# A change to a kernel

A Trainium2 kernel in Tile for eight cores. Each change is traced through the code before it is run; then its result is given, and at the end why.

## The inputs

From the reference program:

~~~python
D_MODEL = 2048
BATCH = 1
SEQ = 512
DEPTH = 1
MIX_WIDTH = D_MODEL
FOURIER_HEAD_DIM = 128
FOURIER_HEADS = (MIX_WIDTH // 2) // FOURIER_HEAD_DIM
FOURIER_WIDTH = FOURIER_HEADS * FOURIER_HEAD_DIM
GMLP_HEAD_DIM = 128
GMLP_HEADS = (MIX_WIDTH - FOURIER_WIDTH) // GMLP_HEAD_DIM
GMLP_WIDTH = GMLP_HEADS * GMLP_HEAD_DIM
CHUNK = 128
IN_WIDTH = FOURIER_WIDTH + 2 * GMLP_WIDTH
D_FF = (-(-8 * D_MODEL // (3 * 256))) * 256
EPS = 1e-6
kernel_name = "hybrid_fnet_gmlp_encoder_block"
_drawn_inputs = setup_float32
def setup_float32(seed: int = 0) -> dict:
    key = jax.random.key(0)
    ks = jax.random.split(key, 16)
    f32 = jnp.float32
    L = DEPTH
    x = jax.random.normal(ks[0], (BATCH, SEQ, D_MODEL), f32)
    norm_mix = 1.0 + 0.02 * jax.random.normal(ks[1], (L, D_MODEL), f32)
    w_in = jax.random.normal(ks[2], (L, D_MODEL, IN_WIDTH), f32) * D_MODEL ** -0.5
    w_fourier = jax.random.normal(ks[3], (L, FOURIER_HEADS, FOURIER_HEAD_DIM, FOURIER_HEAD_DIM), f32) * FOURIER_HEAD_DIM ** -0.5
    sgu_norm = 1.0 + 0.02 * jax.random.normal(ks[4], (L, GMLP_WIDTH), f32)
    w_spatial = jax.random.normal(ks[5], (L, GMLP_HEADS, CHUNK, CHUNK), f32) * CHUNK ** -0.5
    b_spatial = 1.0 + 0.02 * jax.random.normal(ks[6], (L, GMLP_HEADS, CHUNK), f32)
    w_out = jax.random.normal(ks[7], (L, MIX_WIDTH, D_MODEL), f32) * MIX_WIDTH ** -0.5
    norm_ffn = 1.0 + 0.02 * jax.random.normal(ks[8], (L, D_MODEL), f32)
    w_gate = jax.random.normal(ks[9], (L, D_MODEL, D_FF), f32) * D_MODEL ** -0.5
    w_up = jax.random.normal(ks[10], (L, D_MODEL, D_FF), f32) * D_MODEL ** -0.5
    w_down = jax.random.normal(ks[11], (L, D_FF, D_MODEL), f32) * D_FF ** -0.5
    norm_final = 1.0 + 0.02 * jax.random.normal(ks[12], (D_MODEL,), f32)
    return {"x": x, "norm_mix": norm_mix, "w_in": w_in, "w_fourier": w_fourier,
            "sgu_norm": sgu_norm, "w_spatial": w_spatial, "b_spatial": b_spatial,
            "w_out": w_out, "norm_ffn": norm_ffn, "w_gate": w_gate, "w_up": w_up,
            "w_down": w_down, "norm_final": norm_final}
def setup_float32(seed=0):
    import zlib
    import numpy as np
    out = dict(_drawn_inputs(seed))
    spreads = {}
    factors = {'norm_mix': 3.354,
     'sgu_norm': 24.09,
     'b_spatial': 22.946,
     'norm_ffn': 13.978,
     'norm_final': 8.474}
    for name, (base, spread) in spreads.items():
        noise = np.random.default_rng([zlib.crc32(name.encode()), seed]).standard_normal(out[name].shape)
        drawn = base * np.exp(spread * noise) if base else spread * noise
        out[name] = __import__('jax').numpy.asarray(drawn.astype(out[name].dtype))
    for name, factor in factors.items():
        out[name] = (out[name] * factor).astype(out[name].dtype)
    return out
def setup_inputs():
    return {k: jnp.asarray(v).astype(jnp.bfloat16) for k, v in setup_float32(0).items()}
~~~

## The kernel

This version passes the check below.

~~~python
import numpy as np
import ml_dtypes
import concourse.bass as bass
from concourse import mybir
from concourse.replica_groups import get_hbm_peer
BF = mybir.dt.bfloat16
F32 = mybir.dt.float32
I32 = mybir.dt.int32
AF = mybir.ActivationFunctionType
ALU = mybir.AluOpType
ET = mybir.EngineType
ALL = ("core_a", "core_b", "hbm")
COLS = ("hbm", "core_a", "core_b")
GROUPS = [list(range(8))]
D = 2048
EPS = 1e-6
HS = 257
def input_shard_spec():
    return {
        "x": (None, None, "hbm"),
        "w_in": (None, "hbm", None),
        "norm_mix": (None, "hbm"),
        "w_fourier": (None, ALL, None, None),
        "sgu_norm": (None, ALL),
        "w_spatial": (None, ALL, None, None),
        "b_spatial": (None, ALL, None),
        "w_out": (None, None, COLS),
        "w_gate": (None, None, ALL),
        "w_up": (None, None, ALL),
        "w_down": (None, None, COLS),
        "norm_ffn": (None, COLS),
        "norm_final": (COLS,),
    }
def kernel(tc, ins, outs):
    nc = tc.nc
    out = outs[0]
    x = ins["x"]
    w_in = ins["w_in"]
    kk = [np.concatenate([[256], np.arange(0, 256, 4)]), np.arange(2, 256, 4), np.concatenate([np.arange(1, 256, 4), np.arange(3, 256, 4)])]
    sign = np.where(kk[2] % 4 == 1, -1.0, 1.0)[None, :]
    co, si = ([f(2.0 * np.pi * ((np.arange(128)[:, None] * k[None, :]) % 512) / 512.0) for k in kk] for f in (np.cos, np.sin))
    cs_np = np.concatenate([co[0], si[0], co[1], si[1], co[2], sign * si[2], si[2], -sign * co[2]], axis=1)
    d = np.arange(128)
    ang = 2.0 * np.pi * ((d[:, None] * d[None, :]) % 128) / 128.0
    dft_np = np.concatenate([np.cos(ang), np.sin(ang), cs_np], axis=1).astype(ml_dtypes.bfloat16)
    dft_d = nc.inline_tensor(dft_np, name="dft")
    NDFT = dft_np.shape[1]
    with (
        tc.tile_pool(name="const", bufs=1) as cp,
        tc.tile_pool(name="ps", bufs=1, space=bass.MemoryType.PSUM) as pp,
    ):
        dft = cp.tile([128, NDFT], BF, name="dft")
        ch = dft[:, 0:256]
        ident_t = cp.tile([128, 128], BF, name="ident_t")
        ident = ident_t[:]
        gains = cp.tile([8, 128], BF, name="gains")
        gffn = cp.tile([2, 128], BF, name="gffn")
        gF = cp.tile([128, 2], F32, name="gF")
        gT = cp.tile([128, 8], F32, name="gT")
        wf = cp.tile([128, 128], BF, name="wf")
        wsp = cp.tile([128, 128], BF, name="wsp")
        wspT = cp.tile([128, 128], BF, name="wspT")
        chwf = cp.tile([128, 384], BF, name="chwf")
        b_bc = cp.tile([128, 128], BF, name="b_bc")
        g_sgu_b = cp.tile([128, 1], BF, name="g_sgu_b")
        g_sgu = cp.tile([128, 1], F32, name="g_sgu")
        gfin = cp.tile([128, 256], BF, name="gfin")
        ones = cp.tile([128, 128], BF, name="ones")
        warm = cp.tile([128, 512], BF, name="warm")
        wj = cp.tile([128, 4], F32, name="wj")
        nhalf = cp.tile([128, 4], F32, name="nhalf")
        epst = cp.tile([128, 1], F32, name="epst")
        wgu = cp.tile([128, 16, 1408], BF, name="wgu")
        wd = cp.tile([128, 5, 8, 256], BF, name="wd")
        wdh = cp.tile([128, 4, 256], BF, name="wdh")
        x2a = [cp.tile([128, 8, 512], BF, name=f"x2a{c}") for c in range(2)]
        x2own = [cp.tile([128, 512], BF, name=f"x2own{c}") for c in range(2)]
        ssx_all = cp.tile([128, 8, 4], F32, name="ssx_all")
        ss2_all = cp.tile([128, 8, 4], F32, name="ss2_all")
        sq2 = [cp.tile([128, 512], BF, name=f"sq2{c}") for c in range(2)]
        ss2own = cp.tile([128, 4], F32, name="ss2own")
        ssv_all = cp.tile([128, 8, 4], F32, name="ssv_all")
        ssv = cp.tile([128, 4], F32, name="ssv")
        rstd_bc = cp.tile([128, 512], F32, name="rstd_bc")
        rstd2_bc = cp.tile([128, 512], F32, name="rstd2_bc")
        def bank(i, shape=(128, 512), dtype=F32, name=None):
            return pp.tile(list(shape), dtype, tag=f"b{i}", name=name or f"bank{i}")
        def split_hl(hl, src):
            nc.vector.tensor_copy(hl[:, 0:4], src)
            nc.vector.tensor_tensor(out=hl[:, 4:8], in0=src, in1=hl[:, 0:4], op=ALU.subtract)
        def diag(dgi, hl, i):
            nc.vector.tensor_tensor(out=dgi[:], in0=ident.unsqueeze(1).to_broadcast([128, 4, 128]),
                                    in1=hl[:, 4 * i:4 * i + 4].unsqueeze(2).to_broadcast([128, 4, 128]), op=ALU.mult)
        def diag_bc(dst, ps, dgs, evac):
            for i in range(2):
                nc.tensor.matmul(ps[:], lhsT=ones[:], rhs=dgs[i][:].rearrange("p t q -> p (t q)"), start=(i == 0), stop=(i == 1))
            evac(dst, ps[:])
        def rsqrt_mean(dst, src, n, tmp, cols):
            nc.vector.tensor_scalar(out=tmp, in0=src, scalar1=1.0 / n, scalar2=EPS, op0=ALU.mult, op1=ALU.add)
            nc.gpsimd.tensor_tensor(out=dst, in0=tmp, in1=nhalf[:, 0:cols], op=ALU.pow)
        with tc.manual_schedule():
            nc.vector.memset(ones[:], 1.0)
            nc.vector.memset(nhalf[:], -0.5)
            nc.vector.memset(epst[:], EPS)
            nc.gpsimd.affine_select(out=ident, in_=ones[:], pattern=[[-1, 128]], compare_op=ALU.is_equal, fill=0.0, base=0, channel_multiplier=1)
            with tc.tile_pool(name="p1", bufs=1) as p1:
              mixf = p1.tile([128, 8, 512], BF, name="mixf")
              mixg = p1.tile([128, 8, 512], BF, name="mixg")
              other = {z: p1.tile([128, 512], BF, name=f"other_{z}") for z in "vua"}
              with tc.collective(
                    replica_groups=GROUPS,
                    shared_outs=[ssx_all[:], ssv_all[:], mixf[:], mixg[:], x2a[0][:], x2a[1][:]] + [o[:] for o in other.values()],
                    sems=14,
                    stream="a",
              ) as cc:
                wo = p1.tile([128, 16, 256], BF, name="wo")
                yf = p1.tile([128, 513], BF, name="yf")
                yg = p1.tile([128, 512], BF, name="yg")
                xs = p1.tile([128, 4, 1024], BF, name="xs")
                xo = p1.tile([128, 4, 256], BF, name="xo")
                xT = p1.tile([128, 8, 512], BF, name="xT")
                wz = {z: p1.tile([128, 8, 256], BF, name=f"w_{z}") for z in "vua"}
                part = {z: p1.tile([128, 2, 512], BF, name=f"part_{z}") for z in "vua"}
                rad = p1.tile([128, 4, 128], BF, name="rad")
                gev = p1.tile([128, 2, 128], BF, name="gev")
                sqj = [p1.tile([128, 256], BF, name=f"sqj{t}") for t in range(4)]
                ssx = p1.tile([128, 4], F32, name="ssx")
                sst = p1.tile([128, 4], F32, name="sst")
                rstd = p1.tile([128, 4], F32, name="rstd")
                hl = p1.tile([128, 8], BF, name="hl")
                a_sb = p1.tile([128, 4, 128], BF, name="a_sb")
                v_pre = p1.tile([128, 4, 128], F32, name="v_pre")
                v_sb = p1.tile([128, 4, 128], BF, name="v_sb")
                vn = p1.tile([128, 4, 128], BF, name="vn")
                uv_c = p1.tile([128, HS], BF, name="uv_c")
                uv_s = p1.tile([128, HS], BF, name="uv_s")
                dg = [p1.tile([128, 4, 128], BF, name=f"dg{i}") for i in range(2)]
                ut = [p1.tile([128, 256], F32, name=f"ut{b}") for b in range(2)]
                uT = p1.tile([128, 512], BF, name="uT")
                tmpv = p1.tile([128, 4], F32, name="tmpv")
                rstdv = p1.tile([128, 4], F32, name="rstdv")
                svb = p1.tile([128, 512], BF, name="svb")
                x2g = [p1.tile([128, 512], BF, name=f"x2g{c}") for c in range(2)]
                nc.scalar.dma_start(out=gains[:], in_=ins["norm_mix"][0, :].rearrange("(k p) -> k p", p=128))
                nc.scalar.activation(wj[:], nhalf[:], AF.Gelu_apprx_tanh)
                grp_a = nc.scalar.partition_id() // 2
                nc.scalar.dma_start(out=wz["a"][:, 0:4, :], in_=w_in[0].rearrange("(k p) n -> p k n", p=128)[:, 0:4, bass.ds(grp_a * 256, 256)])
                nc.scalar.dma_start(out=gffn[:], in_=ins["norm_ffn"][0, :].rearrange("(k p) -> k p", p=128))
                nc.vector.memset(warm[:], 0.0)
                wps = bank(2, name="wps")
                for i in range(5):
                    nc.tensor.matmul(wps[:], lhsT=warm[:, 0:128], rhs=warm[:], start=True, stop=True)
                wiv = w_in[0].rearrange("(k p) n -> p k n", p=128)
                xv = x[0].rearrange("(t p) d -> p t d", p=128)
                wov = ins["w_out"][0].rearrange("(k p) n -> p k n", p=128)
                wgv = ins["w_gate"][0].rearrange("(h g c p) n -> p c g h n", p=128, c=2, h=2)
                wuv = ins["w_up"][0].rearrange("(h g c p) n -> p c g h n", p=128, c=2, h=2)
                wgu_v = wgu[:].rearrange("p (c g h) n -> p c g h n", c=2, h=2)
                def load(out_, in_, gate=None):
                    dma = nc.sync.dma_start(out=out_, in_=in_)
                    if gate is not None:
                        tc.add_manual_dep(dma.ins, gate.ins.name, mybir.DependencyInfo(mybir.DependencyClass.Sync, mybir.DependencyReason.DATA), reason="load order")
                def load_wo(r0, gate=None):
                    load(wo[:, r0:r0 + 8, :], wov[:, r0:r0 + 8, :], gate)
                def load_gu(c, h, cols, src, lo, hi, gate=None):
                    load(wgu_v[:, c, :, h, cols:cols + hi - lo], src[:, c, :, h, lo:hi], gate)
                def load_first(c, h, gate=None):
                    load_gu(c, h, 640, wgv, 0, 64, gate)
                    load_gu(c, h, 0, wgv, 64, 448)
                    load_gu(c, h, 704, wuv, 0, 320)
                def load_rest(c, gate=None):
                    for h in range(2):
                        load_gu(c, h, 384, wgv, 448, 704, gate)
                        load_gu(c, h, 1024, wuv, 320, 704)
                def load_x(j):
                    nc.sync.dma_start(out=xs[:, :, j * 256:(j + 1) * 256], in_=xv[:, :, j * 256:(j + 1) * 256])
                load_x(0)
                load_x(1)
                load_x(2)
                grp = nc.sync.partition_id() // 2
                pid_v = nc.vector.partition_id()
                half_v = pid_v % 2
                grp_v = pid_v // 2
                def load_w(z, k0, n, gate=None):
                    load(wz[z][:, k0:k0 + n, :], wiv[:, k0:k0 + n, bass.ds(grp * 256 + {"a": 0, "u": 1024, "v": 2048}[z], 256)], gate)
                load_x(3)
                load_w("a", 4, 4)
                load_w("v", 0, 4)
                load_w("v", 4, 4)
                gps = bank(3, (128, 8), BF, name="gps")
                nc.tensor.transpose(gps[:], gains[:], ident_t[0:8, 0:8])
                nc.vector.tensor_copy(gT[:], gps[:])
                def send_pair(key, dst, src):
                    sem = cc.sems[key]
                    for arm in tc.SwitchCoreId([ET.Pool], n=128):
                        peer = get_hbm_peer(arm.pa)
                        cc.remote_dma(dst, src(1 - arm.logical % 2), remote_sem=sem, pid=peer.peer_pid,
                                      routing_id=peer.peer_routing_id, dma_engine_mask=peer.peer_dma_mask)
                    cc.wait_inc(sem, 16, acquire=[dst])
                def gather(dst, src, sem):
                    inc = cc.remote_dma_broadcast_einops(dst, src, remote_sem=cc.sems[sem], repeat="R p f -> S p R f")
                    cc.wait_inc(cc.sems[sem], inc, acquire=[dst])
                a_ps = [bank(i, (128, 2, 256), name="a_ps") for i in (0, 1)]
                v_ps = [bank(i, (128, 2, 256), name="v_ps") for i in (2, 3)]
                def transposes(k):
                    tp = bank(4 + k % 4, (128, 512), BF, name="tp")
                    for t in range(4):
                        nc.tensor.transpose(tp[:, t * 128:(t + 1) * 128], xs[:, t, k * 128:(k + 1) * 128], ident)
                    if k % 2 == 0:
                        nc.scalar.activation(xT[:, k, :], tp[:], AF.Copy, scale=gT[:, k:k + 1])
                    else:
                        nc.vector.tensor_scalar(out=xT[:, k, :], in0=tp[:], scalar1=gT[:, k:k + 1], scalar2=None, op0=ALU.mult)
                def mm_tok(z, ps, k):
                    for t in range(4):
                        nc.tensor.matmul(ps[t // 2][:, t % 2, :], lhsT=xT[:, k, t * 128:(t + 1) * 128], rhs=wz[z][:, k, :], start=(k == 0 and t % 2 == 0), stop=(k == 7), skip_group_check=True)
                def mm_u(b, k):
                    for e in range(2):
                        nc.tensor.matmul(u_ps[b][:, e, :], lhsT=wz["u"][:, k, e * 128:(e + 1) * 128], rhs=xT[:, k, b * 256:(b + 1) * 256], start=(k == 0 and e == 0), stop=(k == 7), skip_group_check=True)
                def evac_tok(key, z, ps):
                    pv = part[z][:].rearrange("p e (t d) -> p e t d", t=4)
                    for t in (0, 2, 1, 3):
                        src = ps[t // 2][:, t % 2, :].rearrange("p (e d) -> p e d", e=2)
                        if t < 2:
                            nc.scalar.activation(pv[:, :, t, :], src, AF.Copy, scale=rstd[:, t:t + 1])
                        else:
                            last = nc.vector.tensor_scalar(out=pv[:, :, t, :], in0=src, scalar1=rstd[:, t:t + 1], scalar2=None, op0=ALU.mult)
                    send_pair(key, other[z][:], lambda e: part[z][:, e, :])
                    return last
                def own(dst, z, lo=0, hi=512):
                    nc.vector.tensor_tensor(out=dst, in0=part[z][:, bass.ds(half_v, 1), lo:hi].rearrange("p e n -> p (e n)"), in1=other[z][:, lo:hi], op=ALU.add)
                for step in ("t0", "t1", "t2", "t3", "a0", "t4", "a1", "t5", "a2", "a3", "t6", "t7", "a4", "a5", "a6", "a7"):
                    k = int(step[1])
                    if step == "t5":
                        for t in range(4):
                            if t % 2:
                                gate = nc.scalar.activation(sqj[t][:], xs[:, t, bass.ds(grp_a * 256, 256)], AF.Square, accum_out=ssx[:, t:t + 1])
                            else:
                                own_x = xs[:, t, bass.ds(grp_v * 256, 256)]
                                nc.vector.scalar_tensor_tensor(out=sqj[t][:], in0=own_x, scalar=1.0, in1=own_x, op0=ALU.mult, op1=ALU.mult, accum_out=ssx[:, t:t + 1])
                        gather(ssx_all[:], ssx[:], 4)
                        load(dft[:], dft_d[:, :], gate)
                        nc.sync.dma_start(out=wf[:], in_=ins["w_fourier"][0, 0])
                        nc.sync.dma_start(out=wsp[:], in_=ins["w_spatial"][0, 0])
                    if step[0] == "t":
                        transposes(k)
                    else:
                        mm_tok("a", a_ps, k)
                nc.vector.tensor_copy(xo[:], xs[:, :, bass.ds(grp_v * 256, 256)])
                nc.vector.tensor_reduce(out=sst[:], in_=ssx_all[:].rearrange("p r t -> p t r"), axis=mybir.AxisListType.X, op=ALU.add)
                rsqrt_mean(rstd[:], sst[:], D, sst[:], 4)
                gate = evac_tok(0, "a", a_ps)
                load_w("u", 0, 4, gate)
                load_w("u", 4, 4)
                load_wo(0)
                nc.sync.dma_start(out=b_bc[:], in_=ins["b_spatial"][0, 0:1, :].to_broadcast([128, 128]))
                nc.sync.dma_start(out=g_sgu_b[:], in_=ins["sgu_norm"][0, :].rearrange("(p o) -> p o", o=1))
                for k in range(8):
                    mm_tok("v", v_ps, k)
                own(a_sb[:].rearrange("p t d -> p (t d)"), "a")
                nc.vector.tensor_tensor(out=rad[:, 0:2, :], in0=a_sb[:, 0:2, :], in1=a_sb[:, 2:4, :], op=ALU.add)
                nc.vector.tensor_tensor(out=rad[:, 2:4, :], in0=a_sb[:, 0:2, :], in1=a_sb[:, 2:4, :], op=ALU.subtract)
                nc.vector.tensor_tensor(out=gev[:, 0, :], in0=rad[:, 0, :], in1=rad[:, 1, :], op=ALU.add)
                nc.vector.tensor_tensor(out=gev[:, 1, :], in0=rad[:, 0, :], in1=rad[:, 1, :], op=ALU.subtract)
                split_hl(hl, rstd[:])
                diag(dg[0], hl, 0)
                gate = evac_tok(1, "v", v_ps)
                load_wo(8, gate)
                cw = bank(7, (128, 256), name="cw")
                nc.tensor.matmul(cw[:, 0:128], lhsT=ch[:, 0:128], rhs=wf[:], start=True, stop=True)
                nc.tensor.matmul(cw[:, 128:256], lhsT=ch[:, 128:256], rhs=wf[:], start=True, stop=True)
                nc.scalar.activation(chwf[:, 0:256], cw[:], AF.Copy, scale=1.0 / 256.0)
                nc.scalar.activation(chwf[:, 256:384], cw[:, 128:256], AF.Copy, scale=-1.0 / 256.0)
                psc = bank(4, (128, HS), name="psc")
                pss = bank(5, (128, HS), name="pss")
                def dft_mm(ps, i):
                    def mm(c0, n, lhsT, col, start, stop):
                        nc.tensor.matmul(ps[:, c0:c0 + n], lhsT=lhsT, rhs=dft[:, 256 + col:256 + col + n], start=start, stop=stop, skip_group_check=True)
                    mm(0, 65, gev[:, 0, :], 65 * i, True, False)
                    mm(65, 64, gev[:, 1, :], 130 + 64 * i, False, False)
                    mm(129, 128, rad[:, 2, :], 258 + 256 * i, False, False)
                    mm(129, 128, rad[:, 3, :], 386 + 256 * i, False, True)
                dft_mm(psc, 0)
                nc.scalar.copy(uv_c[:], psc[:])
                dft_mm(pss, 1)
                nc.vector.tensor_copy(uv_s[:], pss[:])
                diag(dg[1], hl, 1)
                u_ps = [bank(i, (128, 2, 256), name="u_ps") for i in (0, 1)]
                for k in range(3):
                    mm_u(0, k)
                psm = bank(7, (128, HS), name="psm")
                psp = bank(4, (128, HS), name="psp")
                nc.tensor.matmul(psm[:], lhsT=chwf[:, 0:128], rhs=uv_c[:], start=True, stop=False)
                nc.tensor.matmul(psp[:], lhsT=chwf[:, 0:128], rhs=uv_c[:], start=True, stop=False)
                nc.tensor.matmul(psm[:], lhsT=chwf[:, 256:384], rhs=uv_s[:], start=False, stop=True)
                nc.tensor.matmul(psp[:], lhsT=chwf[:, 128:256], rhs=uv_s[:], start=False, stop=True)
                by_k = "p (j lo hi) -> p hi lo j"
                of_ps = "p (hi lo j) -> p hi lo j"
                nc.scalar.copy(yf[:, 0:256].rearrange(by_k, lo=2, hi=2), psm[:, 1:257].rearrange(of_ps, lo=2, hi=2))
                nc.scalar.copy(yf[:, 512:256:-1].rearrange(by_k, lo=2, hi=2), psp[:, 1:257].rearrange(of_ps, lo=2, hi=2))
                nc.scalar.copy(yf[:, 256:257], psm[:, 0:1])
                for b in range(2):
                    own(v_pre[:, 2 * b:2 * b + 2, :].rearrange("p t d -> p (t d)"), "v", 256 * b, 256 * b + 256)
                    nc.scalar.activation(v_sb[:, 2 * b:2 * b + 2, :], v_pre[:, 2 * b:2 * b + 2, :], AF.Gelu_apprx_tanh)
                for t in range(4):
                    gate_v = nc.vector.scalar_tensor_tensor(out=sqj[t][:, 0:128], in0=v_sb[:, t, :], scalar=1.0, in1=v_sb[:, t, :], op0=ALU.mult, op1=ALU.mult, accum_out=ssv[:, t:t + 1])
                gather(ssv_all[:], ssv[:], 5)
                gather(mixf[:, :, 0:256], yf[:, 0:256], 6)
                gather(mixf[:, :, 256:512], yf[:, 256:512], 7)
                for k in range(3, 6):
                    mm_u(0, k)
                rb = bank(6, name="rb")
                diag_bc(rstd_bc[:], rb, dg, nc.scalar.copy)
                for k in range(6, 8):
                    mm_u(0, k)
                wt = bank(5, (128, 128), BF, name="wt")
                nc.tensor.transpose(wt[:], wsp[:], ident)
                nc.scalar.copy(wspT[:], wt[:])
                gfp = bank(2, (128, 2), BF, name="gfp")
                nc.tensor.transpose(gfp[:], gffn[:], ident_t[0:2, 0:2])
                nc.scalar.copy(gF[:], gfp[:])
                def u_part(b):
                    return nc.vector.tensor_tensor(out=part["u"][:, :, b * 256:b * 256 + 256], in0=u_ps[b][:],
                                                   in1=rstd_bc[:, b * 256:b * 256 + 256].unsqueeze(1).to_broadcast([128, 2, 256]), op=ALU.mult)
                u_part(0)
                nc.vector.tensor_reduce(out=tmpv[:], in_=ssv_all[:].rearrange("p r t -> p t r"), axis=mybir.AxisListType.X, op=ALU.add)
                rsqrt_mean(rstdv[:], tmpv[:], 1024, tmpv[:], 4)
                nc.vector.tensor_copy(g_sgu[:], g_sgu_b[:])
                for k in range(8):
                    mm_u(1, k)
                for t in range(4):
                    if t % 2:
                        nc.scalar.activation(vn[:, t, :], v_sb[:, t, :], AF.Copy, scale=rstdv[:, t:t + 1])
                    else:
                        nc.vector.tensor_scalar(out=vn[:, t, :], in0=v_sb[:, t, :], scalar1=rstdv[:, t:t + 1], scalar2=None, op0=ALU.mult)
                gate = u_part(1)
                send_pair(2, other["u"][:], lambda e: part["u"][:, e, :])
                load_gu(0, 0, 640, wgv, 0, 64, gate)
                load_gu(0, 0, 0, wgv, 64, 448)
                ops = {(0, 0): 2, (0, 1): 3, (1, 0): 6, (1, 1): 7}
                ops = {ch_: bank(i, (128, 256), name="ops") for ch_, i in ops.items()}
                order = [(0, 0), (0, 1), (1, 0), (1, 1)]
                def residual(c, h):
                    for t in range(2):
                        nc.tensor.matmul(ops[c, h][:, t * 128:(t + 1) * 128], lhsT=xo[:, 2 * h + t, c * 128:(c + 1) * 128], rhs=ident, start=(t == 0), stop=False, skip_group_check=True)
                def proj(c, h, mix, base, stop=False):
                    for r in range(8):
                        nc.tensor.matmul(ops[c, h][:], lhsT=wo[:, base + r, c * 128:(c + 1) * 128], rhs=mix[:, r, h * 256:h * 256 + 256], start=False, stop=(stop and r == 7), skip_group_check=True)
                for c, h in order:
                    residual(c, h)
                proj(0, 0, mixf, 0)
                proj(1, 0, mixf, 0)
                sv = bank(5, name="sv")
                for t in range(4):
                    nc.tensor.matmul(sv[:, t * 128:(t + 1) * 128], lhsT=vn[:, t, :], rhs=wspT[:], start=True, stop=True)
                for b in range(2):
                    sl = slice(b * 256, b * 256 + 256)
                    own(ut[b][:], "u", b * 256, b * 256 + 256)
                    nc.scalar.activation(uT[:, sl], ut[b][:], AF.Gelu_apprx_tanh)
                for b in range(2):
                    sl = slice(b * 256, b * 256 + 256)
                    nc.vector.scalar_tensor_tensor(
                        out=svb[:, sl].rearrange("p (n q) -> p n q", n=2), in0=sv[:, sl].rearrange("p (n q) -> p n q", n=2),
                        scalar=g_sgu[:], in1=b_bc[:].unsqueeze(1).to_broadcast([128, 2, 128]), op0=ALU.mult, op1=ALU.add)
                    gate = nc.vector.tensor_tensor(out=yg[:, sl], in0=svb[:, sl], in1=uT[:, sl], op=ALU.mult)
                    gather(mixg[:, :, sl], yg[:, sl], 8 + b)
                proj(0, 1, mixf, 0)
                proj(1, 1, mixf, 0)
                load_gu(0, 0, 704, wuv, 0, 320, gate)
                for c, h in order:
                    sl = slice(h * 256, h * 256 + 256)
                    proj(c, h, mixg, 8, stop=True)
                    gate = nc.vector.tensor_scalar(out=x2g[c][:, sl], in0=ops[c, h][:], scalar1=gF[:, c:c + 1], scalar2=None, op0=ALU.mult)
                    gather(x2a[c][:, :, sl], x2g[c][:, sl], 10 + 2 * c + h)
                    nc.scalar.activation(sq2[c][:, sl], ops[c, h][:], AF.Square)
                    nc.scalar.copy(x2own[c][:, sl], ops[c, h][:])
                    if (c, h) == (0, 0):
                        load_first(0, 1, gate)
                for h in range(2):
                    load_first(1, h, gate)
            with tc.tile_pool(name="p2", bufs=1, reuse_waits="tile") as p2:
                acth = p2.tile([64, 8, 512], BF, name="acth")
                acth2 = p2.tile([128, 4, 512], BF, name="acth2")
                acta = [p2.tile([128, 8, 512], BF, name=f"acta{b}") for b in range(5)]
                fin = [p2.tile([128, 8, 256], BF, name=f"fin{t}") for t in range(4)]
                ss2 = p2.tile([128, 4], F32, name="ss2")
                rstd2 = p2.tile([128, 4], F32, name="rstd2")
                hl2 = p2.tile([128, 8], BF, name="hl2")
                dg2 = [p2.tile([128, 4, 128], BF, name=f"dg2{i}") for i in range(2)]
                tgs = [p2.tile([128, 512], F32, name=f"tg{i}") for i in range(2)]
                sgs = [p2.tile([128, 512], BF, name=f"sg{i}") for i in range(2)]
                tus = [p2.tile([128, 512], BF, name=f"tu{i}") for i in range(2)]
                acts = [p2.tile([128, 512], BF, name=f"act{i}") for i in range(2)]
                pay = [p2.tile([128, 256], BF, name=f"pay{t}") for t in range(4)]
                fss = p2.tile([128, 4], F32, name="fss")
                fss_all = p2.tile([128, 4, 8], F32, name="fss_all")
                junk = p2.tile([128, 256], F32, name="junk")
                fs = p2.tile([128, 4], F32, name="fs")
                frs = p2.tile([128, 4], F32, name="frs")
                with tc.collective(
                    replica_groups=GROUPS,
                    shared_outs=[ss2_all[:], fss_all[:], acth[:]] + [a[:] for a in acta] + [f[:] for f in fin],
                    sems=15,
                    stream="a",
                ) as cc:
                    for c in range(2):
                        load_rest(c)
                    nc.sync.dma_start(out=gfin[:], in_=ins["norm_final"][:].rearrange("(o n) -> o n", o=1).to_broadcast([128, 256]))
                    wdv = ins["w_down"][0].rearrange("(r q) n -> q r n", q=704)
                    wdhv = ins["w_down"][0].rearrange("(r two q) n -> two q r n", two=2, q=704)
                    nc.sync.dma_start(out=wdh[0:64, :, :], in_=wdhv[0, 0:64])
                    nc.sync.dma_start(out=wdh[64:128, :, :], in_=wdhv[1, 0:64])
                    for b in range(5):
                        nc.sync.dma_start(out=wd[:, b, :, :], in_=wdv[64 + b * 128:192 + b * 128])
                    def gu_mm(ps, kind, k, start, stop, sl=slice(0, 512)):
                        if kind == "h":
                            w = wgu[:, k, 640:768]
                        else:
                            g, b = kind
                            w = wgu[:, k, g * 768 + b * 128:g * 768 + b * 128 + 128]
                        nc.tensor.matmul(ps[:, sl], lhsT=w, rhs=x2a[k // 8][:, k % 8, sl], start=start, stop=stop, skip_group_check=True)
                    def finish_h(ps):
                        nc.vector.tensor_tensor(out=tgs[0][0:64], in0=ps[0:64], in1=rstd2_bc[0:64], op=ALU.mult)
                        nc.scalar.activation(sgs[0][0:64], tgs[0][0:64], AF.Silu)
                        nc.vector.tensor_tensor(out=tus[0][0:64], in0=ps[64:128], in1=rstd2_bc[64:128], op=ALU.mult)
                        nc.vector.tensor_tensor(out=acts[0][0:64], in0=sgs[0][0:64], in1=tus[0][0:64], op=ALU.mult)
                        inc = cc.remote_dma_broadcast_einops(acth[:], acts[0][0:64], remote_sem=cc.sems[0], repeat="R p f -> S p R f")
                        cc.wait_inc(cc.sems[0], inc, acquire=[acth[:]])
                        av = acth[:].rearrange("p (r two) f -> p r two f", two=2)
                        nc.sync.dma_start(out=acth2[0:64], in_=av[:, :, 0, :])
                        nc.sync.dma_start(out=acth2[64:128], in_=av[:, :, 1, :])
                    def finish_pair(b, g_ps, u_ps):
                        i = (b + 1) % 2
                        nc.vector.tensor_tensor(out=tgs[i][:], in0=g_ps[:], in1=rstd2_bc[:], op=ALU.mult)
                        nc.scalar.activation(sgs[i][:], tgs[i][:], AF.Silu)
                        nc.vector.tensor_tensor(out=tus[i][:], in0=u_ps[:], in1=rstd2_bc[:], op=ALU.mult)
                        nc.vector.tensor_tensor(out=acts[i][:], in0=sgs[i][:], in1=tus[i][:], op=ALU.mult)
                        inc = cc.remote_dma_broadcast_einops(acta[b][:], acts[i][:], remote_sem=cc.sems[1 + b], repeat="R p f -> S p R f")
                        cc.wait_inc(cc.sems[1 + b], inc, acquire=[acta[b][:]])
                    bk = {"h": 0, (0, 0): 1, (1, 0): 4, (0, 1): 5, (1, 1): 2, (0, 2): 3, (1, 2): 6, (0, 3): 0, (1, 3): 1, (0, 4): 4, (1, 4): 5}
                    ps = {}
                    first = ["h", (0, 0), (1, 0), (0, 1), (1, 1), (0, 2)]
                    for kind in first:
                        ps[kind] = bank(bk[kind], name="gu")
                    for slots, h in (((0, 2, 4, 6), 0), ((0, 2, 4, 6), 1), ((1, 3, 5, 7), 0), ((1, 3, 5, 7), 1)):
                        for k in slots:
                            for kind in first:
                                gu_mm(ps[kind], kind, k, k == 0 and h == 0, False, slice(h * 256, h * 256 + 256))
                        if h == 0 and slots[0] == 1:
                            st = bank(6, (128, 4), name="st")
                            for t in range(4):
                                for c in range(2):
                                    nc.tensor.matmul(st[:, t:t + 1], lhsT=sq2[c][:, t * 128:(t + 1) * 128], rhs=ones[:, 0:1], start=(c == 0), stop=(c == 1))
                            nc.vector.tensor_copy(ss2own[:], st[:])
                            inc = cc.remote_dma_broadcast_einops(ss2_all[:], ss2own[:], remote_sem=cc.sems[10], repeat="R p f -> S p R f")
                            cc.wait_inc(cc.sems[10], inc, acquire=[ss2_all[:]])
                    nc.vector.tensor_reduce(out=ss2[:], in_=ss2_all[:].rearrange("p r t -> p t r"), axis=mybir.AxisListType.X, op=ALU.add)
                    rsqrt_mean(rstd2[:], ss2[:], D, ss2[:], 4)
                    rb2 = bank(7, name="rb2")
                    split_hl(hl2, rstd2[:])
                    for i in range(2):
                        diag(dg2[i], hl2, i)
                    for k in range(8, 16):
                        for kind in first:
                            gu_mm(ps[kind], kind, k, False, k == 15)
                        if k == 13:
                            diag_bc(rstd2_bc[:], rb2, dg2, nc.scalar.copy)
                    finish_h(ps["h"])
                    finish_pair(0, ps[(0, 0)], ps[(1, 0)])
                    finish_pair(1, ps[(0, 1)], ps[(1, 1)])
                    for kind in [(1, 2), (0, 3), (1, 3), (0, 4), (1, 4)]:
                        ps[kind] = bank(bk[kind], name="gu")
                        for k in range(16):
                            gu_mm(ps[kind], kind, k, k == 0, k == 15)
                        if kind[0] == 1:
                            b = kind[1]
                            finish_pair(b, ps[(0, b)], ps[(1, b)])
                    dps = [bank(i, (128, 256), name="dps")[:] for i in (2, 7, 3, 6)]
                    def down(t, lhs, rhs, stop=False):
                        nc.tensor.matmul(dps[t], lhsT=lhs, rhs=rhs, start=False, stop=stop, skip_group_check=True)
                    osball = p2.tile([128, 4, 2, 4, 256], BF, name="osball")
                    def finish_out(t):
                        nc.vector.tensor_reduce(out=fs[:, t:t + 1], in_=fss_all[:, t, :], axis=mybir.AxisListType.X, op=ALU.add)
                        nc.scalar.activation(fs[:, t:t + 1], fs[:, t:t + 1], AF.Sqrt, scale=1.0 / D, bias=epst[:])
                        nc.vector.reciprocal(frs[:, t:t + 1], fs[:, t:t + 1])
                        src = fin[t][:].rearrange("p (g h) n -> p g h n", h=2)
                        rs = frs[:, t:t + 1]
                        nc.vector.tensor_scalar(out=osball[:, t, 0], in0=src[:, :, 0, :], scalar1=rs, scalar2=None, op0=ALU.mult)
                        nc.sync.dma_start(out=out[0, t * 128:(t + 1) * 128, 0:1024], in_=osball[:, t, 0].rearrange("p g n -> p (g n)"))
                        nc.scalar.activation(osball[:, t, 1, 2:4], src[:, 2:4, 1, :], AF.Copy, scale=rs)
                        nc.vector.tensor_scalar(out=osball[:, t, 1, 0:2], in0=src[:, 0:2, 1, :], scalar1=rs, scalar2=None, op0=ALU.mult)
                        nc.scalar.dma_start(out=out[0, t * 128:(t + 1) * 128, 1024:2048], in_=osball[:, t, 1].rearrange("p g n -> p (g n)"))
                    for t in range(4):
                        for c in range(2):
                            nc.tensor.matmul(dps[t][:, c * 128:(c + 1) * 128], lhsT=x2own[c][:, t * 128:(t + 1) * 128], rhs=ident, start=(c == 0), stop=False, skip_group_check=True)
                    for t in range(4):
                        for j in range(4):
                            down(t, acth2[:, j, t * 128:(t + 1) * 128], wdh[:, j, :])
                        for b in range(5):
                            for r in range(8):
                                down(t, acta[b][:, r, t * 128:(t + 1) * 128], wd[:, b, r, :], stop=(b == 4 and r == 7))
                        nc.scalar.activation(junk[:], dps[t], AF.Square, accum_out=fss[:, t:t + 1])
                        inc = cc.remote_dma_broadcast_einops(fss_all[:, t, :].unsqueeze(2), fss[:, t:t + 1], remote_sem=cc.sems[11 + t], repeat="R p f -> S p R f")
                        cc.wait_inc(cc.sems[11 + t], inc, acquire=[fss_all[:, t, :].unsqueeze(2)])
                        nc.vector.tensor_tensor(out=pay[t][:], in0=dps[t], in1=gfin[:], op=ALU.mult)
                        inc = cc.remote_dma_broadcast_einops(fin[t][:], pay[t][:], remote_sem=cc.sems[6 + t], repeat="R p f -> S p R f")
                        cc.wait_inc(cc.sems[6 + t], inc, acquire=[fin[t][:]])
                        if t > 0:
                            finish_out(t - 1)
                    finish_out(3)
~~~

## The check

Each version is built for the chip and then run in the instruction-level simulator with its race detector on. The run must end, and the outputs must be finite and agree with the reference within bounds. A version can fail by a data race, a semaphore race, a deadlock, NaN or inf, wrong values, a read of memory that it has not written, or a refusal by the build. The simulator fills memory that was never written with NaN and refuses most reads of bytes that still belong to an earlier tile. Tile gives a tile its slot at its first write; tiles of one tag take their slots in the order in which the code first writes them, while other ready work may be reordered; a deadlock over slots is found when the kernel is built. The race detector takes semaphore waits and drains, with what follows from them, as order. Queue order serves between TensorE's matmuls and transposes, except in the row-tile case below; on another engine it does not order a compute instruction's write after an earlier compute instruction's read, whatever the distance. It also counts as data races, when nothing orders them, two engines on one PSUM bank and 32-partition quadrant, reads included; two matmuls from different row tiles of one tiling mode into one bank and quadrant; and two Pool instructions in which different Q7 cores both read or both write the same 16 partitions, the cores being counted from each operand's start partition. A wait on an engine's compute instruction covers its earlier compute instructions. Most reads of SBUF or PSUM bytes last written under another tensor's name are refused, padding included.

## Change 1, to the kernel above

~~~diff
--- before.py
+++ after.py
@@ -2,6 +2,8 @@
 import ml_dtypes
 import concourse.bass as bass
 from concourse import mybir
+from concourse.kernels.custom_comms.operand import get_peer_info
+from concourse.libnrt import PhysicalAddress, logical_to_physical_core_id
 from concourse.replica_groups import get_hbm_peer
 BF = mybir.dt.bfloat16
 F32 = mybir.dt.float32
@@ -478,6 +480,15 @@
                     def down(t, lhs, rhs, stop=False):
                         nc.tensor.matmul(dps[t], lhsT=lhs, rhs=rhs, start=False, stop=stop, skip_group_check=True)
                     osball = p2.tile([128, 4, 2, 4, 256], BF, name="osball")
+                    def send_root(dst, src, sem):
+                        for arm in tc.SwitchCoreId([ET.Pool], n=256):
+                            node, rank = arm.node_id_4, arm.logical % 8
+                            core = [PhysicalAddress.from_phys(logical_to_physical_core_id(arm.logical - rank + r, node), node_id=node) for r in range(8)]
+                            to = get_peer_info(core[rank], core[0])
+                            cc.remote_dma(dst[:, rank, :], src[:], remote_sem=sem, pid=to.peer_pid, routing_id=to.peer_routing_id, dma_engine_mask=to.peer_dma_mask)
+                            if rank == 0:
+                                total = sum(bin(get_peer_info(core[r], core[0]).peer_dma_mask).count("1") for r in range(8))
+                                cc.wait_inc(sem, total, acquire=[dst[:]])
                     def finish_out(t):
                         nc.vector.tensor_reduce(out=fs[:, t:t + 1], in_=fss_all[:, t, :], axis=mybir.AxisListType.X, op=ALU.add)
                         nc.scalar.activation(fs[:, t:t + 1], fs[:, t:t + 1], AF.Sqrt, scale=1.0 / D, bias=epst[:])
@@ -498,12 +509,15 @@
                         for b in range(5):
                             for r in range(8):
                                 down(t, acta[b][:, r, t * 128:(t + 1) * 128], wd[:, b, r, :], stop=(b == 4 and r == 7))
+                        if t > 0:
+                            finish_out(t - 1)
                         nc.scalar.activation(junk[:], dps[t], AF.Square, accum_out=fss[:, t:t + 1])
                         inc = cc.remote_dma_broadcast_einops(fss_all[:, t, :].unsqueeze(2), fss[:, t:t + 1], remote_sem=cc.sems[11 + t], repeat="R p f -> S p R f")
                         cc.wait_inc(cc.sems[11 + t], inc, acquire=[fss_all[:, t, :].unsqueeze(2)])
                         nc.vector.tensor_tensor(out=pay[t][:], in0=dps[t], in1=gfin[:], op=ALU.mult)
-                        inc = cc.remote_dma_broadcast_einops(fin[t][:], pay[t][:], remote_sem=cc.sems[6 + t], repeat="R p f -> S p R f")
-                        cc.wait_inc(cc.sems[6 + t], inc, acquire=[fin[t][:]])
-                        if t > 0:
-                            finish_out(t - 1)
+                        if t < 3:
+                            inc = cc.remote_dma_broadcast_einops(fin[t][:], pay[t][:], remote_sem=cc.sems[6 + t], repeat="R p f -> S p R f")
+                            cc.wait_inc(cc.sems[6 + t], inc, acquire=[fin[t][:]])
+                        else:
+                            send_root(fin[t], pay[t], cc.sems[6 + t])
                     finish_out(3)
~~~

### Trace

1. The diff, hunk by hunk.
   - Imports: `get_peer_info`, `PhysicalAddress`, `logical_to_physical_core_id`. No buffer is touched.
   - `send_root`: a `tc.SwitchCoreId([ET.Pool], n=256)` whose arms each issue one `cc.remote_dma` into `dst[:, rank, :]`. Only the arm with `rank == 0` issues `cc.wait_inc(sem, total, acquire=[dst[:]])`.
   - Tail loop: `finish_out(t - 1)` moves from the end of trip t to after the `down` matmuls and before the `Square`. Buffers: `fs`, `frs`, `fss_all`, `fin[t-1]`, `osball`.
   - Tail loop: trips 0, 1, 2 keep the broadcast into `fin[t]` on `cc.sems[6 + t]`. Trip 3 calls `send_root(fin[3], pay[3], cc.sems[9])`. `finish_out(3)` stays unconditional.

2. The moved `finish_out`. At t=0 the guard skips it. At t=1 the order is matmuls into `dps[1]` (bank 7), then `finish_out(0)`, then `Square` on `dps[1]`. At t=3 it is `finish_out(2)`, then `Square` on `dps[3]` (bank 6). Could the earlier place make cores wait on each other for ever? `finish_out(0)` needs `fss_all[:, 0, :]` and `fin[0]`, whose sends were all issued in trip 0 before any core entered trip 1. Trip 0 contains no `finish_out`, so each core reaches those sends from its own matmuls and the earlier gathers. By the same step, trip t-1's sends need only `finish_out(t-2)`. The chain ends at trip 0, so no cycle arises.

3. Does the move disturb shared small buffers? `fs[:, t:t+1]` and `frs[:, t:t+1]` use one column per t, `osball[:, t]` one block per t, and `fss[:, t:t+1]` one column. `finish_out(t-1)` uses column t-1 while the `Square` writes column t of `fss`. The columns are disjoint, and Tile generates the semaphores for those that touch. The `Square` on ScalarE and the `pay` multiply on VectorE both read bank `dps[t]`; those two instructions are in their former order, and Tile serializes two engines on one bank of one tensor. No fault here.

4. Shapes and legality in `send_root`. `fin[3]` is `[128, 8, 256]`; `dst[:, rank, :]` is `[128, 256]`, and `src[:]` is `pay[3]`, `[128, 256]`, both BF. Ranks 0 to 7 fill the eight slots, 256 columns each. Both operands lie in SBUF, so the DMA route exists. `rank = arm.logical % 8` and the slot order match the broadcast's `R`, if R follows the logical order in the group, as `GROUPS = [list(range(8))]` indicates. `n=256` against the former `n=128` and the attribute `node_id_4` rest on a builder whose lines are left out.

5. Semaphore count on the root. The wait takes `total`, the sum over r of the bits in the mask of the route from `core[r]` to `core[0]`. `send_pair` waits for 16 on one remote DMA with a mask from `get_hbm_peer`. Does a remote DMA raise its semaphore by the number of engines in its mask? The Trainium skill's DMA page says each participating engine's last descriptor posts +1, with the sequencer making up the remainder on an ordinary HWDGE copy; for a masked remote DMA it does not settle the count. A bit count agrees with 16 for a full 16-bit mask. The summing code is plainly built for this rule, and nothing printed contradicts it. All eight sends must land for the sum, so on the root the wait covers all of `fin[3]`. `cc.sems[9]` is within `sems=15` and, with 0, 1–5, 6–8, 10 and 11–14 used elsewhere, is used by nothing else.

6. Who writes `fin[3]` on ranks 1 to 7? Every arm's destination is resolved by `to = get_peer_info(core[rank], core[0])`. Rank 1 writes slot 1 of `fin[3]` on core 0; rank 7 writes slot 7 on core 0; rank 0 writes slot 0 on itself. No arm has a destination on cores 1 to 7. Before the change, `remote_dma_broadcast_einops(fin[t][:], ...)` filled all eight slots on every core. Those writes are now gone for t=3. A search for another writer finds none: `fin[3]` appears in the creation list, in `shared_outs`, in this call and in `finish_out`. `shared_outs` names the buffer, and no instruction printed there stores bytes into it.

7. Is the read of `fin[3]` also restricted to rank 0? The last line is `finish_out(3)` with no switch round it. On every core it runs `src = fin[t][:].rearrange("p (g h) n -> p g h n", h=2)`, then `tensor_scalar(out=osball[:, 3, 0], in0=src[:, :, 0, :], ...)` on VectorE, then the ScalarE `activation` and a second `tensor_scalar` on `src[:, :, 1, :]`. Together these read all eight slots. `rs` itself is sound on every core, since `fss_all[:, 3, :]` is still broadcast. So cores 1 to 7 read eight slots with no data in them.

8. What do those bytes hold on cores 1 to 7? `p2` opens after `p1` closes. Taken in declaration order, `p2` puts 8 KiB (`acth`), 4 KiB (`acth2`) and 40 KiB (`acta`) before `fin`, so `fin[3]` falls about 64 to 68 KiB into the pool. `p1` holds `mixf`, `mixg`, `wo`, `xs` and `xT` at 8 KiB each, `w_*` 12 KiB, `part_*` 6 KiB and many smaller tiles, more than 80 KiB in all. On that layout the bytes last belonged to a `p1` tile, and the simulator refuses such a read. If the allocator chose fresh bytes instead, they were never written and hold NaN. The exact address is the builder's, but either case is a read of data that no one wrote under this name.

9. Could the absence of a wait on ranks 1 to 7 show first as a hang or a race? Those arms contain no `wait_inc`, so nothing there blocks. No write to their `fin[3]` exists, so no unordered write under that name can pair with the read. Does it help if only the root's output is compared? The read still executes on the other cores, and the check refuses it there whichever output is compared.

10. Weighing. The moved `finish_out` closes by steps 2 and 3, and the root's side is coherent as far as printed. The certain fault is on ranks 1 to 7: `finish_out(3)` reads `fin[3]`, which only rank 0 receives. It does not depend on schedule. A refused read is the expected first sign; NaN reaching `osball` is the nearest alternative. A builder refusal of the one-arm `wait_inc` is possible but unsupported by a printed line. The forecast is failure by reading memory not written under that tile.

Verdict before the run: it reads memory that it has not written, or goes out of bounds (chance of passing: 5 in 100).

### Result

The version read memory that it had not written, or went out of bounds.

~~~text
concourse.bass_interp.WorkerFailure: Worker process crashed during simulation: 2 (exit code 1), 3 (exit code 1), 4 (exit code 1), 6 (exit code 1), 7 (exit code 1)
Worker 2 raised RuntimeError: Attempt to read data for sbuf tensor fin3_992 (id: 94) accessed memory that's potentially conflicting with
- part_a_163 (line 125, id: 57)
- rad_164 (line 126, id: 58)
- gev_165 (line 127, id: 59)
- sqj0_166 (line 128, 
~~~

## Trying a fix

Steps 6 to 8 found this fault. The message, cut after `sqj0_166`, has worker 2 reading `fin3_992` (id 94) over `part_a_163` (line 125) and other `p1` tiles. Workers 2, 3, 4, 6 and 7 crash, all non-root ranks; only rank 0 may run `finish_out(3)`.

~~~diff
--- before.py
+++ after.py
@@ -521,3 +521,5 @@
                         else:
                             send_root(fin[t], pay[t], cc.sems[6 + t])
-                    finish_out(3)
+                    for arm in tc.SwitchCoreId([ET.Activation, ET.DVE, ET.SP], n=256):
+                        if arm.logical % 8 == 0:
+                            finish_out(3)
~~~

Only rank 0 now reads `fin[3]`, and it received all eight slots; its reads come after the join of the sending switch and wait for the total. Cores 1 to 7 read neither `fin[3]` nor `osball[:, 3]`. They also leave rows 384 to 511 of `out` unwritten, which fails if their copies are compared. A switch over three engines with empty arms likely builds, but no printed line shows one. Chance of passing: 62 in 100.

The patched version passed the check.

The pass confirms that restricting `finish_out(3)` to rank 0 removes the refused read, and that the check accepts rows 384 to 511 of `out` left unwritten on cores 1 to 7; the patched version was not run on a chip. It cures the fault and keeps the whole change, but gives up interleaving inside the switch. `ET.DVE`, `ET.SP` and the empty arms were guesses at left-out lines, which the build accepted.

## Why change 1 failed

The rule that decides the case comes from the check: most reads of bytes last written under another tensor's name are refused, this one included. Before the change, `remote_dma_broadcast_einops(fin[t][:], ...)` filled all eight slots on every core in trip 3 too, so the unconditional `finish_out(3)` had data everywhere. On a chip the failing version would compute the last 128 rows from leftover bytes on seven cores.

The trace in hindsight. Steps 6 to 8 decided it: one receiver, eight readers, reused `p1` bytes.

Step 2 has one false clause: trip 0's sends are not all issued "before any core entered trip 1", since no barrier there keeps the cores together. Each core issues its own sends before its own trip 1, and that is enough for the step's conclusion that no cycle arises.

Recounted: `fin[3]` starts at 8 + 4 + 40 + 12 = 64 KiB into `p2` and ends at 68. The large `p1` tiles that step 8 names come to 40 + 12 + 6 = 58 KiB, and the smaller tiles bring `p1` above 80 KiB, as that step says. Step 8 left the address to the builder, and the message settles that the bytes were reused.

Step 5's count for a masked remote DMA and step 4's `n=256` and `node_id_4` rested on unseen lines. The patched version's pass shows that the simulator accepts them, which settles nothing for a chip. Step 10's doubt that the builder might refuse a `wait_inc` in one arm also closes, since the version was built and run.

Step 9 is right that nothing hangs: `cc.wait_inc` by default holds no engine, and the join of the arms pads the count of those without it.

To carry over. When a broadcast to all cores is narrowed to a send to one, check every later read of the destination that still runs on the others, and what their bytes hold.
